# Strassen products of the FFN input projection: one joint high/low matmul in the first product, high and low weight parts in one tile, a separate slot pool for the sum sets, and a smaller DMA scratch

A Trainium2 kernel in Tile, reviewed for correctness before it was run.

## The reference

~~~python
import math
import jax, jax.numpy as jnp
from jax import lax
import numpy as np
D_MODEL = 2048
BATCH = 1
SEQ = 256
DEPTH = 2
N_REC = DEPTH // 2
N_ATTN = DEPTH - N_REC
LRU_WIDTH = D_MODEL
LRU_BLOCKS = 8
LRU_BLOCK_W = LRU_WIDTH // LRU_BLOCKS
CONV_WIDTH = 4
LRU_C = 8.0
HEAD_DIM = 64
N_HEADS = D_MODEL // HEAD_DIM
N_KV_HEADS = N_HEADS // 8
GROUP = N_HEADS // N_KV_HEADS
WINDOW = 128
BLOCK = 128
D_FF = ((8 * D_MODEL // 3 + 255) // 256) * 256
NORM_EPS = 1e-6
NEG_INF = -1e30
kernel_name = "yoco_rglru_swa_sink_hybrid"
def rms_norm(x, g):
    x32 = x.astype(jnp.float32)
    y = x32 * lax.rsqrt(jnp.mean(x32 * x32, axis=-1, keepdims=True) + NORM_EPS)
    return (y * g.astype(jnp.float32)).astype(x.dtype)
def swiglu_ffn(x, g, w_in, w_out):
    h = rms_norm(x, g)
    gate, up = jnp.split(h @ w_in, 2, axis=-1)
    return x + (jax.nn.silu(gate) * up) @ w_out
def causal_depthwise_conv(x, w, b):
    c = x.shape[-1]
    y = lax.conv_general_dilated(
        x, w[:, None, :], window_strides=(1,), padding=[(CONV_WIDTH - 1, 0)],
        dimension_numbers=("NWC", "WIO", "NWC"), feature_group_count=c)
    return y + b
def block_diag_linear(x, w, b):
    bsz, s, wd = x.shape
    xg = x.reshape(bsz, s, LRU_BLOCKS, LRU_BLOCK_W)
    y = jnp.einsum("bsnc,ncd->bsnd", xg, w).reshape(bsz, s, wd)
    return y + b
def rg_lru(xb, w_rg, b_rg, w_ig, b_ig, lam):
    r = jax.nn.sigmoid(block_diag_linear(xb, w_rg, b_rg).astype(jnp.float32))
    i = jax.nn.sigmoid(block_diag_linear(xb, w_ig, b_ig).astype(jnp.float32))
    log_a = -LRU_C * r * jax.nn.softplus(-lam.astype(jnp.float32))
    a = jnp.exp(log_a)
    u = jnp.sqrt(-jnp.expm1(2.0 * log_a)) * (i * xb.astype(jnp.float32))
    def combine(left, right):
        a_l, u_l = left
        a_r, u_r = right
        return a_l * a_r, a_r * u_l + u_r
    _, h = lax.associative_scan(combine, (a, u), axis=1)
    return h.astype(xb.dtype)
def recurrent_block(x, g, w_in, conv_w, conv_b, w_rg, b_rg, w_ig, b_ig, lam, w_out):
    h = rms_norm(x, g)
    y_branch, x_branch = jnp.split(h @ w_in, 2, axis=-1)
    xb = causal_depthwise_conv(x_branch, conv_w, conv_b)
    hs = rg_lru(xb, w_rg, b_rg, w_ig, b_ig, lam)
    return x + (hs * jax.nn.gelu(y_branch)) @ w_out
def shared_kv(x, g, w_kv, k_g):
    bsz, s, _ = x.shape
    nblk = s // BLOCK
    h = rms_norm(x, g)
    k, v = jnp.split(h @ w_kv, 2, axis=-1)
    k = rms_norm(k.reshape(bsz, s, N_KV_HEADS, HEAD_DIM), k_g)
    v = v.reshape(bsz, s, N_KV_HEADS, HEAD_DIM)
    def band(t):
        t = t.reshape(bsz, nblk, BLOCK, N_KV_HEADS, HEAD_DIM)
        prev = jnp.concatenate([jnp.zeros_like(t[:, :1]), t[:, :-1]], axis=1)
        return jnp.concatenate([prev, t], axis=2)
    return band(k), band(v)
def window_mask(nblk):
    q_pos = jnp.arange(BLOCK)[:, None] + BLOCK
    k_pos = jnp.arange(2 * BLOCK)[None, :]
    rel = q_pos - k_pos
    band_ok = (rel >= 0) & (rel < WINDOW)
    exists = (jnp.arange(nblk)[:, None, None] > 0) | (k_pos[None] >= BLOCK)
    return band_ok[None] & exists
def attn_block(x, g, w_q, q_g, sinks, w_o, k_band, v_band):
    bsz, s, _ = x.shape
    nblk = s // BLOCK
    h = rms_norm(x, g)
    q = rms_norm((h @ w_q).reshape(bsz, s, N_KV_HEADS, GROUP, HEAD_DIM), q_g)
    q = q.reshape(bsz, nblk, BLOCK, N_KV_HEADS, GROUP, HEAD_DIM)
    scores = jnp.einsum("bnqhgd,bnkhd->bnhgqk", q, k_band,
                        preferred_element_type=jnp.float32) * (1.0 / math.sqrt(HEAD_DIM))
    mask = window_mask(nblk)[None, :, None, None, :, :]
    scores = jnp.where(mask, scores, NEG_INF)
    sink = jnp.broadcast_to(
        sinks.astype(jnp.float32).reshape(N_KV_HEADS, GROUP)[None, None, :, :, None, None],
        scores.shape[:-1] + (1,))
    probs = jax.nn.softmax(jnp.concatenate([scores, sink], axis=-1), axis=-1)[..., :-1]
    out = jnp.einsum("bnhgqk,bnkhd->bnqhgd", probs.astype(v_band.dtype), v_band)
    return x + out.reshape(bsz, s, N_HEADS * HEAD_DIM) @ w_o
def setup_inputs(seed: int = 0) -> dict:
    key = jax.random.key(seed)
    ks = jax.random.split(key, 24)
    f32 = jnp.float32
    def nrm(k, shape, fan_in):
        return jax.random.normal(k, shape, f32) * (fan_in ** -0.5)
    def gain(k, shape):
        return 1.0 + 0.02 * jax.random.normal(k, shape, f32)
    def bias(k, shape):
        return 0.01 * jax.random.normal(k, shape, f32)
    a8 = jax.random.uniform(ks[13], (N_REC, LRU_WIDTH), f32, 0.9, 0.999)
    s_lam = a8 ** (1.0 / LRU_C)
    lru_lambda = jnp.log(s_lam) - jnp.log1p(-s_lam)
    return {
        "x": jax.random.normal(ks[0], (BATCH, SEQ, D_MODEL), f32),
        "norm1_g": gain(ks[1], (DEPTH, D_MODEL)),
        "norm2_g": gain(ks[2], (DEPTH, D_MODEL)),
        "ffn_w_in": nrm(ks[3], (DEPTH, D_MODEL, 2 * D_FF), D_MODEL),
        "ffn_w_out": nrm(ks[4], (DEPTH, D_FF, D_MODEL), D_FF),
        "lru_w_in": nrm(ks[5], (N_REC, D_MODEL, 2 * LRU_WIDTH), D_MODEL),
        "lru_conv_w": nrm(ks[6], (N_REC, CONV_WIDTH, LRU_WIDTH), CONV_WIDTH),
        "lru_conv_b": bias(ks[7], (N_REC, LRU_WIDTH)),
        "lru_w_rg": nrm(ks[8], (N_REC, LRU_BLOCKS, LRU_BLOCK_W, LRU_BLOCK_W), LRU_BLOCK_W),
        "lru_b_rg": bias(ks[9], (N_REC, LRU_WIDTH)),
        "lru_w_ig": nrm(ks[10], (N_REC, LRU_BLOCKS, LRU_BLOCK_W, LRU_BLOCK_W), LRU_BLOCK_W),
        "lru_b_ig": bias(ks[11], (N_REC, LRU_WIDTH)),
        "lru_lambda": lru_lambda,
        "lru_w_out": nrm(ks[12], (N_REC, LRU_WIDTH, D_MODEL), LRU_WIDTH),
        "kv_norm_g": gain(ks[14], (D_MODEL,)),
        "w_kv": nrm(ks[15], (D_MODEL, 2 * N_KV_HEADS * HEAD_DIM), D_MODEL),
        "k_norm_g": gain(ks[16], (HEAD_DIM,)),
        "w_q": nrm(ks[17], (N_ATTN, D_MODEL, N_HEADS * HEAD_DIM), D_MODEL),
        "q_norm_g": gain(ks[18], (N_ATTN, HEAD_DIM)),
        "sinks": 0.5 * jax.random.normal(ks[19], (N_ATTN, N_HEADS), f32),
        "w_o": nrm(ks[20], (N_ATTN, N_HEADS * HEAD_DIM, D_MODEL), N_HEADS * HEAD_DIM),
    }
def reference(x, norm1_g, norm2_g, ffn_w_in, ffn_w_out, lru_w_in, lru_conv_w, lru_conv_b,
              lru_w_rg, lru_b_rg, lru_w_ig, lru_b_ig, lru_lambda, lru_w_out,
              kv_norm_g, w_kv, k_norm_g, w_q, q_norm_g, sinks, w_o):
    k_band = None
    v_band = None
    for layer in range(DEPTH):
        if layer < N_REC:
            i = layer
            x = recurrent_block(x, norm1_g[layer], lru_w_in[i], lru_conv_w[i], lru_conv_b[i],
                                lru_w_rg[i], lru_b_rg[i], lru_w_ig[i], lru_b_ig[i],
                                lru_lambda[i], lru_w_out[i])
        else:
            if layer == N_REC:
                k_band, v_band = shared_kv(x, kv_norm_g, w_kv, k_norm_g)
            j = layer - N_REC
            x = attn_block(x, norm1_g[layer], w_q[j], q_norm_g[j], sinks[j], w_o[j],
                           k_band, v_band)
        x = swiglu_ffn(x, norm2_g[layer], ffn_w_in[layer], ffn_w_out[layer])
    return x
_drawn_inputs = setup_inputs
def setup_inputs(seed=0):
    import zlib
    import numpy as np
    out = dict(_drawn_inputs(seed))
    spreads = {}
    factors = {'norm1_g': 4.498,
     'norm2_g': 2.81,
     'lru_b_rg': 8.0,
     'lru_b_ig': 8.0,
     'kv_norm_g': 8.0,
     'k_norm_g': 8.0,
     'q_norm_g': 8.0,
     'sinks': 33.924}
    for name, (base, spread) in spreads.items():
        noise = np.random.default_rng([zlib.crc32(name.encode()), seed]).standard_normal(out[name].shape)
        drawn = base * np.exp(spread * noise) if base else spread * noise
        out[name] = __import__('jax').numpy.asarray(drawn.astype(out[name].dtype))
    for name, factor in factors.items():
        out[name] = (out[name] * factor).astype(out[name].dtype)
    return out
~~~

## The kernel before

This version passed the check below.

Parts that the change does not touch are left out, as marked.

~~~python
import math
from collections import deque
from contextlib import ExitStack
import numpy as np
import concourse.bacc as bacc
import concourse.bass as bass
import concourse.tile as tile
from concourse import mybir
from concourse.bass_utils import run_bass_kernel_spmd
F32 = mybir.dt.float32
F32R = mybir.dt.float32r
AF = mybir.ActivationFunctionType
ALU = mybir.AluOpType
P = 128
D = 2048
T = 256
DFF = 5632
ND = D // P
NH = DFF // P
HD = 64
EPS = 1e-6
NEG = -1e30
GK = math.sqrt(2.0 / math.pi)
C_N1A, C_N2A, C_N1B, C_N2B, C_KVG = 0, 16, 32, 48, 64
C_CW, C_CB, C_BR, C_BI, C_LAM = 80, 144, 160, 176, 192
C_GK, C_GQ, C_SINK = 208, 209, 210
NPAR = 210 + 64
K_ONE, K_BLK, K_ID = 0, 128, 256
K_HS, K_MASK = 384, 416
K_PREV, K_OWN = 416 + 384, 416 + 512
NCON = 416 + 640
class Val:
    def __init__(self, ap=None):
        self.ap = ap
        self.ready = False
class Trunk:
    LD = 4
    LC = 3
    ORDER = "x0 x1 x2 g0 x3 g1 y0 g2 g3 y1 g4 g5 y2 g6 g7 y3"
    NORM0 = 4
    NORM = 6
    VISIT = 3
    MISC = 5
    SPARE = 500.0
    LATER = (740.0, 900.0, 1000.0)
    DEBT = 2500.0
    WARM = 15
    SYNC = (0, 2, 5)
    RUNS = 3
    DVE_TICK = 640.0
    ACT_TICK = 800.0
    NS = 4
    AHEAD = 8
    OWN = 2
    LS = 2
    SPACE = 14
    def __init__(self, ctx, tc, dram):
        self.tc, self.nc, self.d = tc, tc.nc, dram
        nc = self.nc
        const = ctx.enter_context(tc.tile_pool(name="const", bufs=1))
        psum = ctx.enter_context(tc.tile_pool(name="psum", bufs=1, space=bass.MemoryType.PSUM))
        tmp = ctx.enter_context(tc.tile_pool(name="tmp", bufs=1))
        self.tmp = tmp
        self.par = const.tile([P, NPAR], F32, name="par")
        self.con = const.tile([P, NCON], F32, name="con")
        self.cc = const.tile([P, 32], F32, name="cc")
        self.x = [const.tile([P, 4, T], F32, name=f"x{i}") for i in range(4)]
        self.slots = deque(range(58))
        self.spool = const
        self.held = {}
        self.raw = [const.tile([P, 1024], F32, name=f"raw{i}") for i in range(4)]
        self.hi = [const.tile([P, 1024], F32R, name=f"hi{i}") for i in range(4)]
        self.lo = [const.tile([P, 1024], F32R, name=f"lo{i}") for i in range(4)]
        self.banks = deque(psum.tile([P, 512], F32, name=f"b{i}") for i in range(8))
        self.misc = 0
        self.started = False
        self.xin = 0
        self.other = None
        self.summing = False
        self.opening = None
        self.sets = None
        self.runs = 0
        self.since = 0
        self.hold = False
        self.tmps = deque(const.tile([P, T], F32, name=f"t{i}") for i in range(4))
        self.halves = deque(const.tile([P, T], F32, name=f"h{i}") for i in range(8))
        self.rstd = [const.tile([P, T + 2], F32, name=f"rstd{i}") for i in range(2)]
        self.acc = const.tile([P, T], F32, name="acc")
        self.sq = deque(const.tile([P, T], F32, name=f"sq{i}") for i in range(2))
        self.jobs = []
        self.bg = deque()
        self.tick = -2 * self.LD
        self.dve = 0.0
        self.act = 0.0
# ... lines 95 to 99 left out
    def a(self, out, in_, func=AF.Copy, **kw):
        self.act += 100 + 0.833 * self._n(out)
        self.nc.scalar.activation(out, in_, func, **kw)
    def pe(self, ns):
        self.dve -= ns
        self.act -= ns
    def tt(self, out, a, b, op):
        self.dve += 69 + 1.042 * self._n(out)
        self.nc.vector.tensor_tensor(out, a, b, op)
    def stt(self, out, a, s, b, op0, op1):
        self.dve += 69 + 1.042 * self._n(out)
        self.nc.vector.scalar_tensor_tensor(out, a, s, b, op0, op1)
    def ts(self, out, a, s1, s2, op0, op1=None):
        self.dve += 69 + 0.6 * self._n(out)
        if op1 is None:
            self.nc.vector.tensor_scalar(out, a, s1, None, op0)
        else:
            self.nc.vector.tensor_scalar(out, a, s1, s2, op0, op1)
    def rcp(self, out, a):
        self.dve += 69 + 8.4 * self._n(out)
        self.nc.vector.reciprocal(out, a)
    def slot(self, dt=F32R):
        i = self.slots.popleft()
        s = self.spool.tile([P, 2 * T], dt, tag=f"s{i}", name=f"s{i}")
        self.held[id(s)] = (i, s)
        return s
    def free(self, s):
        self.slots.append(self.held.pop(id(s))[0])
    def half(self):
        if self.halves:
            return self.halves.popleft()
        s = self.slot(F32)
        h = s[:, 0:T]
        self.held[id(h)] = (s, h)
        return h
    def free_half(self, h):
        if id(h) in self.held:
            self.free(self.held.pop(id(h))[0])
        else:
            self.halves.append(h)
    def t(self):
        b = self.tmps.popleft()
        self.tmps.append(b)
        return b
    def bank(self):
        return self.banks.popleft()
    def free_bank(self, b):
        self.banks.append(b)
    def room(self):
        return self.misc < self.MISC and self.banks
    def mbank(self):
        self.misc += 1
        return self.banks.popleft()
    def free_mbank(self, b):
        self.misc -= 1
        self.banks.append(b)
    def spawn(self, gen):
        self.bg.append([self.tick, gen])
    def _step(self, task):
        try:
            w = next(task[1])
            if w:
                task[0] = self.tick + w
            return True
        except StopIteration:
            self.bg.remove(task)
            return False
    def run_bg(self):
        self.dve = min(max(self.dve - self.DVE_TICK, -self.SPARE), self.DEBT)
# ... lines 169 to 177 left out
    def need(self, v):
        while not v.ready:
            self.hold = False
            for task in list(self.bg):
                self._step(task)
# ... lines 183 to 189 left out
    def load(self, i):
# ... lines 191 to 198 left out
            dma(self.x[0][:, 1:2, :], self.d["x"][:, 1:2, :])
            dma(raw[:, 512:1024], src[:, 512:1024])
        elif i == 1:
            dma(raw[:, 0:512], src[:, 0:512])
            dma(raw[:, 512:1024], src[:, 512:1024])
        else:
            dma(raw, src)
        if len(self.jobs[i]) > 2:
            self.sums(i)
        if i == 0:
            self.xin = 2
        elif i % 2 and i < ND - 1:
            dma(self.x[(i + 1) // 4][:, (i + 1) % 4:(i + 1) % 4 + 2, :], self.d["x"][:, i + 1:i + 3, :])
            self.xin = i + 3
        elif i == 8:
            dma(self.par[:, C_N1A + 16:NPAR], self.d["par"][:, C_N1A + 16:NPAR])
        elif i == 10:
            dma(self.con, self.d["con"])
    def sums(self, i):
        raw, tt = self.raw[i % 4], self.nc.gpsimd.tensor_tensor
        if not self.sets:
            self.sets = deque([self.slot(F32), self.slot(F32)] + [self.slot() for _ in range(4)] for _ in range(2))
        s = self.sets.popleft()
        self.sets.append(s)
        self.jobs[i][2]["set"] = s
        b = raw[:, :].rearrange("p (b t) -> p b t", b=4)
        two = lambda q: q.rearrange("p (b t) -> p b t", b=2)
        tt(two(s[0][:, :]), b[:, 0:3:2, :], b[:, 1::-1, :], ALU.subtract)
        tt(s[1][:, 0:T], raw[:, 2 * T:3 * T], s[0][:, 0:T], ALU.subtract)
        tt(s[1][:, T:2 * T], raw[:, 3 * T:4 * T], s[1][:, 0:T], ALU.subtract)
    def split_sums(self, i):
        if len(self.jobs[i]) > 2:
            s = self.jobs[i][2]["set"]
            for z, a, b in ((s[0], s[2], s[3]), (s[1], s[4], s[5])):
                with self.tc.issue_after(self.behind[0]):
                    self.nc.scalar.activation(a, z, AF.Copy)
                with self.tc.issue_after(self.behind[1]):
                    self.nc.vector.tensor_tensor(b, z, a.bitcast(F32), ALU.subtract)
            self.dve += 1400
            self.act += 1200
    def split(self, i):
        raw, hi, lo = self.raw[i % 4], self.hi[i % 4], self.lo[i % 4]
        if len(self.jobs[i]) > 2:
            q = slice(T, 1024)
            high = self.nc.scalar.activation(hi[:, q], raw[:, q], AF.Copy)
            low = self.nc.vector.tensor_tensor(lo[:, q], raw[:, q], hi[:, q].bitcast(F32), ALU.subtract)
            self.behind = [self.ins(high), self.ins(low)]
            return
        n = 512 if i < 3 else 1024
        for c in range(0, 1024, n):
            q = slice(c, c + n)
            high = self.ins(self.nc.scalar.activation(hi[:, q], raw[:, q], AF.Copy))
            if i == 1:
                self.opening = high
            low = self.nc.vector.tensor_tensor(lo[:, q], raw[:, q], hi[:, q].bitcast(F32), ALU.subtract)
            self.behind = [high, self.ins(low)]
    def warm(self):
        z = self.lo[3]
        self.nc.vector.memset(z[:, 0:T].bitcast(F32), 0.0)
        p = self.bank()
        for _ in range(self.WARM):
            self.nc.tensor.matmul(p[:, 0:T], z[:, 0:P], z[:, 0:T], start=True, stop=True)
        self.free_bank(p)
    def stream(self):
        n = len(self.jobs)
        self.warm()
        for i in range(-self.LD, n):
            self.tick = 2 * i
            if i + self.LD < n:
                self.load(i + self.LD)
            if 0 <= i + self.LC < n:
                self.split(i + self.LC)
            if 0 <= i + self.LS < n:
                self.split_sums(i + self.LS)
            if i >= 0:
                self.jobs[i][1](self.hi[i % 4], self.lo[i % 4])
            else:
                self.half_tick()
            self.run_bg()
        self.drain()
    PARTS = {"h": (1, 0, 2 * T), "a": (1, 0, T), "b": (1, T, 2 * T), "l": (0, 0, T)}
    def products(self, todo, st, hi, lo, x2, last, keep=False, paired=False):
        ps, begun = st["ps"], st["begun"]
        rest, half, n = list(todo), len(todo) // 2, 0
        ticked = False
        while rest:
            if not ticked and n >= half and not (self.since == 0 and rest[0][2] == "h"):
                self.half_tick()
                ticked = True
            if self.other is not None:
                self.runs = self.RUNS
            if not keep and self.runs and rest[0][2] != "h":
                left = set(rest)
                run = [(k, f) for k in range(2) for f in range(4) if ps[f][1] and (k, f, "a") in left
                       and (k, f, "b") in left][:3]
                new = ps[rest[0][1]][1] and ps[rest[0][1]][2] not in begun
                due = self.other is not None or self.since % 3 == 1 and self.since > 3
                if len(run) == 3 and (new or due and ps[run[0][1]][2] in begun):
                    self.runs -= 1
                    rest = [(k, f, "h") for k, f in run] + [q for q in rest if q[:2] not in run or q[2] == "l"]
            k, f, p = rest.pop(0)
            n += 1 + (p == "h")
            self.since = 0 if p == "h" else self.since + 1
            high, c0, c1 = self.PARTS[p]
            w = (hi if high else lo)[:, k * 512 + f * P:k * 512 + f * P + P]
            args = (ps[f][0][:, 0:c1 - c0], w, x2[k][:, c0:c1])
            kw = dict(start=ps[f][2] not in begun, stop=last and all(q[1] != f for q in rest), skip_group_check=paired)
            if self.other is not None and p == "h":
                with self.tc.issue_after(self.other):
                    self.nc.tensor.matmul(*args, **kw)
            else:
                self.nc.tensor.matmul(*args, **kw)
            self.other = None
            begun.add(ps[f][2])
    def pe_other(self, *args, **kw):
        f = kw.pop("f", self.nc.tensor.matmul)
        if self.other is None:
            self.other = self.ins(f(*args, **kw))
        else:
            with self.tc.issue_after(self.other):
                self.other = self.ins(f(*args, **kw))
    @staticmethod
    def ins(i):
        return getattr(i, "ins", i)
    def group(self, src, nk, xs, done, last=False, sync=(), paired=False, jobs=None, packed=False):
        st = {}
        jobs = self.jobs if jobs is None else jobs
        both = [(k, f) for k in range(2) for f in range(4)]
        for c in range(nk // 2):
            def mm(hi, lo, c=c):
                if c == 0:
                    if paired:
                        ps = [self.bank() for _ in range(2)]
                        st["ps"] = [(ps[f // 2][:, f % 2 * T:f % 2 * T + T], False, f // 2, f % 2) for f in range(4)]
                        st["bank"] = ps
                    elif packed:
                        ps = [self.bank() for _ in range(3)]
                        st["ps"] = [(ps[0], True, 0, 1), (ps[1], True, 1, 1)]
                        st["ps"] += [(ps[2][:, f * T:f * T + T], False, 2, f) for f in range(2)]
                        st["bank"] = ps
                    else:
                        ps = [self.bank() for _ in range(4)]
                        st["ps"] = [(p, bool(sync) and f < 2, f, 1) for f, p in enumerate(ps)]
                        st["bank"] = ps
                    st["begun"] = set()
                    self.hold = self.hold and (packed or paired == 1)
                elif packed and c == 1:
                    self.hold = False
                elif c >= nk // 2 - (1 if packed else 2) and not paired:
                    self.hold = True
                x2 = [self.need(xs[2 * c + kt]) for kt in range(2)]
                keep = not self.started
                if keep:
                    self.started = True
                    todo = [(k, f, p) for k in range(2) for q in ("ab", "l") for f in range(4)
                            for p in ("h" if q == "ab" and k == 0 and f < 2 else q)]
                elif c == nk // 2 - 1:
                    todo = [(k, f, p) for f in range(4) for k in range(2) for p in "abl"]
                else:
                    if c in sync:
                        self.runs = max(self.runs, 1)
                    two = [f for f in range(4) if st["ps"][f][1]]
                    one = [f for f in range(4) if f not in two]
                    order = [(one, "ab"), (one, "l")] + [(two, q) for q in (("ab", "l") if c == 0 else ("l", "ab"))]
                    todo = [(k, f, p) for g, q in order for k in range(2) for f in g for p in q]
                self.products(todo, st, hi, lo, x2, c == nk // 2 - 1, keep, bool(paired or packed))
                if last:
                    for q in x2:
                        self.free(q)
                if c == nk // 2 - 1:
                    done([(p, two, st["bank"][b] if last_of else None) for p, two, b, last_of in st["ps"]])
            jobs.append((src(c), mm))
    def strassen(self, src, xs, forms, done, last, left):
        st = {}
        jobs = []
        for c in range(ND // 2):
            part = {}
            def mm(hi, lo, c=c, part=part):
                if c == 0:
                    st["ps"] = [self.bank() for _ in range(4)]
                    st["begun"] = set()
                ps = st["ps"]
                x2 = [self.need(xs[2 * c + kt]) for kt in range(2)]
                fh, fl = self.need(forms[c])
                A = lambda kt, b: tuple(x2[kt][:, q + b * P:q + b * P + P] for q in (0, T))
                S = lambda n: tuple(q[:, n * P:n * P + P] for q in (fh, fl))
                B = lambda n: tuple(q[:, n * T:n * T + T] for q in (hi, lo))
                s = part["set"]
                t1, t3, t2, t4 = (tuple(s[n + q][:, h * T:h * T + T] for q in (0, 1)) for n in (2, 4) for h in range(2))
                todo = [(0, 0, A(0, 0), B(1)), (1, 1, A(1, 0), B(3)), (1, 0, S(1), t2), (2, 0, S(0), t1),
                        (2, 1, S(2), t3), (3, 0, S(3), B(2)), (3, 1, A(1, 1), t4)]
                if 0 < c < ND // 2 - 1:
                    todo = [todo[q] for q in (0, 1, 5, 3, 4, 2, 6)]
                if self.other is not None:
                    self.runs = self.RUNS
                    self.other = None
                for n, (b, h, w, m) in enumerate(todo):
                    if n == 4:
                        self.half_tick()
                    for i, j in ((0, 0), (0, 1), (1, 0)):
                        self.nc.tensor.matmul(ps[b][:, h * T:h * T + T], w[i], m[j], start=b not in st["begun"],
                                              stop=c == ND // 2 - 1 and i == 1, skip_group_check=True)
                        st["begun"].add(b)
                        self.since += 1
                left[0] -= 1
                if last and c == ND // 2 - 1:
                    for q in self.sets:
                        for t in q:
                            self.free(t)
                    self.sets = None
                if last:
                    for q in (fh, fl):
                        self.free(q)
                if c == ND // 2 - 1:
                    done(ps)
            jobs.append((src(c), mm, part))
        return jobs
    def form(self, c, col, out):
        while len(self.slots) < self.SPACE:
            yield 1
        g, z = self.slot(F32), self.slot(F32)
        for h in range(2):
            k = 2 * c + h
# ... lines 422 to 424 left out
        tt = self.nc.gpsimd.tensor_tensor
        tt(s[0], a21, a22, ALU.add)
        tt(s[2], a11, a21, ALU.subtract)
        tt(s[1], s[0], a11, ALU.subtract)
        tt(s[3], a12, s[1], ALU.subtract)
        yield 3
        fh, fl = self.slot(), self.slot()
        self.a(fh, z)
        self.tt(fl, z, fh.bitcast(F32), ALU.subtract)
        self.free(g)
        self.free(z)
        out[c].ap = (fh, fl)
        out[c].ready = True
        yield
    def pull(self, bank, o=None, r=None):
        ps, two, free = bank
        o = self.half() if o is None else o
        if two:
            t = self.t()
            self.a(t, ps[:, T:2 * T])
            self.tt(o, ps[:, 0:T], t, ALU.add)
            if r is not None:
                self.tt(o, o, r, ALU.mult)
        elif r is not None:
            self.tt(o, ps[:, 0:T], r, ALU.mult)
        else:
            self.a(o, ps[:, 0:T])
        if free is not None:
# ... lines 453 to 457 left out
    def gained(self, k, gains):
        xt = self.x[k // 4][:, k % 4, :]
        for col, vals, *_ in gains:
            g = self.par[:, col + k:col + k + 1]
            s = self.slot()
            if k in (2, 3) and self.opening is not None:
                with self.tc.issue_after(self.opening):
                    self.a(s[:, 0:T], xt, scale=g)
            else:
                self.a(s[:, 0:T], xt, scale=g)
            self.stt(s[:, T:2 * T], xt, g, s[:, 0:T].bitcast(F32), ALU.mult, ALU.subtract)
            vals[k].ap = s
            vals[k].ready = True
    def prep_tile(self, k, gains):
        self.gained(k, gains)
        yield
        yield from self.squares(k)
    def squares(self, k):
        xt = self.x[k // 4][:, k % 4, :]
        sq = self.sq.popleft()
        self.sq.append(sq)
        if k == 0:
            self.a(self.acc, xt, AF.Square)
        else:
            self.a(sq, xt, AF.Square)
            self.tt(self.acc, self.acc, sq, ALU.add)
        yield
    def rsqrt(self, y, m, t):
# ... lines 486 to 488 left out
        self.tt(t, t, m, ALU.mult)
        self.ts(t, t, -0.5, 1.5, ALU.mult, ALU.add)
        self.tt(y, y, t, ALU.mult)
    def norm(self, r, wait=NORM):
# ... lines 493 to 497 left out
        one = self.con[:, K_ONE:K_ONE + P]
        self.pe_other(ps[:, 0:T], one, self.acc, start=True, stop=True)
        n = T
        if r:
            n = T + 2
            for b in range(2):
                self.pe_other(ps[:, T + b:T + b + 1], self.acc[:, b * P:(b + 1) * P],
                              self.con[:, K_ONE:K_ONE + 1], start=True, stop=True)
        yield 1
        y, m, t = (q[:, 0:n] for q in (self.rstd[r], self.nm, self.nt))
        self.ts(m, ps[:, 0:n], 1.0 / D, EPS, ALU.mult, ALU.add)
        self.free_mbank(ps)
        self.rsqrt(y, m, t)
        self.rv[r].ready = True
    def residual(self, g, ps, gains, r, out=None):
        for f in range(4):
            xt = self.x[g][:, f, :]
            p, two, free = ps[f]
            self.tt(xt, xt, p[:, 0:T], ALU.add)
            if two:
                t = self.t()
                self.a(t, p[:, T:2 * T])
                self.tt(xt, xt, t, ALU.add)
            if free is not None:
                self.free_bank(free)
# ... lines 523 to 539 left out
        self.spawn(task())
    def project(self, w, nk, xs, gains, r, out=None, late=False):
        first = [[], []]
        for g in range(4):
# ... lines 544 to 546 left out
            if late and g < 2:
                self.group(src, nk, xs, done, paired=1 + g, jobs=first[g])
                if g:
                    self.jobs += [j for both in zip(*first) for j in both]
            else:
                self.group(src, nk, xs, done, g == 3, () if out is not None and g == 3 else self.SYNC)
    def ffn(self, l, xs, forms, r, gains, rn, out=None):
        hid = [Val() for _ in range(NH)]
        w = self.d[f"ffn_in{l}"]
        one = self.con[:, K_ID:K_ID + P]
        turns, ordinary = [], []
        left = [self.NS * ND // 2]
        def later(g, s):
            while left[0]:
                yield 1
            for h in range(2):
                while len(self.slots) < 2:
                    yield 1
                q = self.slot()
                self.split_act(q, s[:, h * T:h * T + T])
                hid[2 * g + h].ap = q
                hid[2 * g + h].ready = True
                yield
            self.free(s)
        for g in range(self.NS):
            def fast(ps, g=g):
                c1, U, V = self.t(), self.slot(F32), self.slot(F32)
                two = lambda q: q.rearrange("p (b t) -> p b t", b=2)
                twice = lambda q: q.unsqueeze(1).broadcast_to([P, 2, T])
                self.a(c1, ps[0][:, 0:T])
                self.tt(two(U[:, :]), two(ps[1][:, :]), twice(c1[:, :]), ALU.add)
                self.tt(two(V[:, :]), two(ps[2][:, :]), twice(U[:, 0:T]), ALU.add)
                self.tt(U[:, 0:T], ps[2][:, 0:T], V[:, T:2 * T], ALU.add)
                self.tt(V, ps[3], V, ALU.add)
                for b in ps:
                    self.free_bank(b)
                def task():
                    while not self.rv[r].ready:
                        yield 1
                    rs = [self.rstd[r][:, T + b:T + b + 1] for b in range(2)]
                    for q, s in ((U, 0), (V, 1)):
                        self.a(q[:, T:2 * T], q[:, T:2 * T], AF.Silu, scale=rs[s])
                    yield
                    for q, k, s in ((V, U, 0), (U, V, 1)):
                        self.stt(q[:, 0:T], q[:, 0:T], rs[s], k[:, T:2 * T], ALU.mult, ALU.mult)
                    yield 4
                    while not self.room():
                        yield 1
                    p = self.mbank()
                    for h in range(2):
                        for b, q in enumerate((V, U)):
                            self.pe_other(p[:, h * T + b * P:h * T + b * P + P], q[:, h * P:h * P + P], one,
                                          f=self.nc.tensor.transpose)
                    yield 1
                    self.free(U)
                    self.free(V)
                    s = self.slot(F32)
                    self.a(s, p)
                    self.free_mbank(p)
# ... lines 606 to 609 left out
        for g in range(self.NS, NH // 2):
            def done(ps, g=g):
                rs = self.rstd[r][:, 0:T]
                early = not self.rv[r].ready
                v = [self.pull(p, r=None if early else rs) for p in ps]
                def task():
                    while not self.rv[r].ready:
                        yield 1
                    both = None
                    for h in range(2):
# ... lines 620 to 625 left out
                        if both is not None or h == 0 and left[0]:
                            if h == 0:
                                both = self.slot(F32)
                            self.tt(both[:, h * T:h * T + T], ga, up, ALU.mult)
                            self.free_half(ga)
# ... lines 631 to 633 left out
                        self.tt(ga, ga, up, ALU.mult)
                        while not self.slots:
                            yield 1
                        s = self.slot()
                        self.split_act(s, ga)
                        self.free_half(ga)
                        self.free_half(up)
                        hid[2 * g + h].ap = s
                        hid[2 * g + h].ready = True
                        yield
                    if both is not None:
                        yield from later(g, both)
                self.spawn(task())
            self.group(lambda c, g=g: w[g, c], ND, xs, done, g == NH // 2 - 1, self.SYNC,
                       paired=2 * (g <= (self.OWN + 1) * self.NS), jobs=ordinary)
        n = len(turns)
# ... lines 650 to 655 left out
    def decay(self):
# ... lines 657 to 661 left out
        self.a(u, u, AF.Exp, scale=-1.0)
        self.ts(q, u, 2.0, None, ALU.add)
        self.rcp(q, q)
        self.tt(s, u, q, ALU.mult)
        self.tt(w, s, s, ALU.mult)
        self.ts(z, w, 1.0 / 15, 1.0 / 13, ALU.mult, ALU.add)
        for d in (11, 9, 7, 5, 3, 1):
            self.tt(z, z, w, ALU.mult)
            self.ts(z, z, 1.0 / d, None, ALU.add)
        self.tt(z, z, s, ALU.mult)
        self.ts(w, la, -1.0, 0.0, ALU.mult, ALU.max)
        self.stt(z, z, 2.0, w, ALU.mult, ALU.add)
        self.ts(cc[:, 0:16], z, -8.0, None, ALU.mult)
        self.ts(cc[:, 16:32], z, -4.0, None, ALU.mult)
    def scaled(self, o, bank):
        if self.rv[0].ready:
            self.pull(bank, o, self.rstd[0][:, 0:T])
        else:
            self.late.append(o)
            self.pull(bank, o)
    def rescale(self):
# ... lines 683 to 688 left out
    def lru(self, gains, rn):
# ... lines 690 to 737 left out
        def gates(n):
            def mm(hi, lo):
                x2 = [self.need(xb[2 * n + kt]) for kt in range(2)]
                ps = [self.bank() for _ in range(2)]
# ... lines 742 to 766 left out
        def recur(v):
            A = lambda s: s[:, 0:T]
            B = lambda s: s[:, T:2 * T]
# ... lines 770 to 839 left out
    def kv(self, xs, r, gains):
# ... lines 841 to 846 left out
        def done(ps):
# ... lines 848 to 851 left out
            def task():
# ... lines 853 to 872 left out
                for j in range(2):
                    A, B = (sl[j][:, h * T:(h + 1) * T] for h in range(2))
# ... lines 875 to 897 left out
        for c in range(8):
            def mm(hi, lo, c=c):
                if c == 0:
                    st["ps"] = [self.bank() for _ in range(4)]
# ... lines 902 to 938 left out
    def attn(self, xs, r, gains, rn):
# ... lines 940 to 1007 left out
        def pairs():
            A = B = C = None
            n = 0
            while n < ND or A or B or C:
# ... lines 1012 to 1054 left out
                A, B, C = nextA, C, None
                if new:
                    sc = [self.slot(F32) for _ in range(2)]
                    yield from softmax(new[0], new[2], ps, sc)
                    C = (new[0], sc)
# ... lines 1060 to 1062 left out
        for g in range(4):
            def done(ps, g=g):
# ... lines 1065 to 1069 left out
                def task():
# ... lines 1071 to 1086 left out
                    for f in range(4):
                        self.pe_other(p[32 * f:32 * f + 32, 0:T], con[:, K_HS:K_HS + 32], v[f][:, T:2 * T],
                                      start=True, stop=True)
                    h = self.half()
                    self.a(h, p[:, 0:T])
                    self.summing = False
                    yield
                    yield 1
                    for b in range(2):
                        self.pe_other(p[:, T + b * P:T + b * P + P], h[:, b * P:b * P + P], one, f=nc.tensor.transpose)
                    self.free_half(h)
                    yield 1
                    rr, m, t = (self.rrs[g][:, 16 * i:16 * i + 16] for i in range(3))
                    for b in range(2):
                        self.ts(m[:, 8 * b:8 * b + 8], p[:, T + b * P:T + b * P + P:16], r2[:, b:b + 1], EPS,
                                ALU.mult, ALU.add)
                    self.free_mbank(p)
                    for q in v:
# ... lines 1105 to 1110 left out
                    for f in range(4):
                        todo.append((4 * g + f, qs[f], rr))
                    if g == 0:
                        self.spawn(pairs())
                    yield
                self.spawn(task())
            self.group(lambda c, g=g: w[g, c], ND, xs, done, g == 3, self.SYNC, packed=True)
        self.project(self.d["w_o"], ND, at, gains, rn, late=True)
    def run(self):
        nc, d = self.nc, self.d
        const = self.tmp
        self.nm = const.tile([P, T + 2], F32, name="nm")
        self.nt = const.tile([P, T + 2], F32, name="nt")
        self.r2 = const.tile([P, 2], F32, name="r2")
        self.rrs = [const.tile([P, 48], F32, name=f"rr{i}") for i in range(4)]
        self.rv = {i: Val() for i in range(4)}
        self.rstd = {0: self.rstd[0], 1: self.rstd[1], 2: self.rstd[0], 3: self.rstd[1]}
        vals = lambda: [Val() for _ in range(ND)]
        self.xs0, x1, xk, x2, x3 = (vals() for _ in range(5))
        def first():
            for k in range(ND):
                while k >= self.xin:
                    yield 1
# ... lines 1134 to 1137 left out
            self.opening = None
            for k in range(ND - 2, ND):
                yield from self.squares(k)
            yield from self.norm(0, self.NORM0)
            self.decay()
        self.spawn(first())
        f1, f3 = ([Val() for _ in range(ND // 2)] for _ in range(2))
        self.lru([(C_N2A, x1, f1)], 1)
        self.ffn(0, x1, f1, 1, [(C_KVG, xk)], 2)
# ... lines 1147 to 1175 left out
def kernel(x, norm1_g, norm2_g, ffn_w_in, ffn_w_out, lru_w_in, lru_conv_w, lru_conv_b,
           lru_w_rg, lru_b_rg, lru_w_ig, lru_b_ig, lru_lambda, lru_w_out,
           kv_norm_g, w_kv, k_norm_g, w_q, q_norm_g, sinks, w_o):
    arr = {}
    arr["x"] = np.ascontiguousarray(np.asarray(x)[0].T.reshape(ND, P, T).transpose(1, 0, 2))
    par = [feat(norm1_g[0]), feat(norm2_g[0]), feat(norm1_g[1]), feat(norm2_g[1]), feat(kv_norm_g)]
    par += [feat(lru_conv_w[0][j]) for j in range(4)]
    par += [feat(lru_conv_b[0]), feat(lru_b_rg[0]), feat(lru_b_ig[0]), feat(lru_lambda[0])]
    par += [np.tile(k_norm_g, 2)[:, None], np.tile(q_norm_g[0], 2)[:, None]]
    sk = np.asarray(sinks)[0].reshape(16, 1, 2)
    par += [np.tile(np.tile(sk, (1, 2, 1)).reshape(1, 64), (P, 1))]
    arr["par"] = np.ascontiguousarray(np.concatenate([np.asarray(p) for p in par], axis=1))
    arr["con"] = constants()
    arr["lru_in"] = tiles(lru_w_in[0])
    g = np.stack([np.asarray(lru_w_rg)[0], np.asarray(lru_w_ig)[0]], axis=1)
    arr["gate"] = np.ascontiguousarray(g.reshape(8, 2, 2, P, 256).transpose(0, 3, 1, 2, 4)).reshape(8, P, 1024)
    arr["lru_out"] = tiles(lru_w_out[0])
    arr["kv"] = tiles(w_kv)[0]
    arr["w_q"] = tiles(w_q[0])
    arr["w_o"] = tiles(w_o[0])
    for l in range(2):
        wi = np.asarray(ffn_w_in)[l].reshape(D, 2, NH, P).transpose(0, 2, 1, 3).reshape(D, 2 * DFF)
        arr[f"ffn_in{l}"] = quarters(tiles(wi), Trunk.NS)
        arr[f"ffn_out{l}"] = tiles(ffn_w_out[l])
    nc = bacc.Bacc("TRN2", target_bir_lowering=False, num_devices=1)
    dram = {n: nc.dram_tensor(f"in_{n}", v.shape, F32, kind="ExternalInput").ap() for n, v in arr.items()}
    dram["out"] = nc.dram_tensor("out_y", (P, ND, T), F32, kind="ExternalOutput").ap()
    with tile.TileContext(nc) as tc:
        with ExitStack() as ctx:
            trunk = Trunk(ctx, tc, dram)
            trunk.run()
    r = run_bass_kernel_spmd(nc, [{f"in_{n}": v for n, v in arr.items()}], core_ids=[0])
    y = r.results[0]["out_y"]
    return np.ascontiguousarray(y.transpose(1, 0, 2).reshape(1, D, T).transpose(0, 2, 1))
~~~

## The change

The first Strassen product multiplies the same stationary high part by the high and the low weights in two 256-column matmuls. The high and low parts now lie in one tile per buffer, so a single 512-column matmul can stream both; the two halves of bank 0 are added when the bank is drained. The eight split-sum slots get their own pool, and shrinking the DMA scratch from 16 KiB to 2 KiB per partition pays for the seven extra slots.

~~~diff
--- before.py
+++ after.py
@@ -49,8 +49,11 @@
     RUNS = 3
     DVE_TICK = 640.0
     ACT_TICK = 800.0
     NS = 4
+    SLOTS = 57
+    ODD = 8
+    SCRATCH = 2048
     AHEAD = 8
     OWN = 2
     LS = 2
     SPACE = 14
@@ -64,14 +67,17 @@
         self.par = const.tile([P, NPAR], F32, name="par")
         self.con = const.tile([P, NCON], F32, name="con")
         self.cc = const.tile([P, 32], F32, name="cc")
         self.x = [const.tile([P, 4, T], F32, name=f"x{i}") for i in range(4)]
-        self.slots = deque(range(58))
+        self.slots = deque(range(self.SLOTS))
+        self.odd = deque(range(self.SLOTS, self.SLOTS + self.ODD))
         self.spool = const
         self.held = {}
         self.raw = [const.tile([P, 1024], F32, name=f"raw{i}") for i in range(4)]
-        self.hi = [const.tile([P, 1024], F32R, name=f"hi{i}") for i in range(4)]
-        self.lo = [const.tile([P, 1024], F32R, name=f"lo{i}") for i in range(4)]
+        self.parts = [const.tile([P, 2, 1024], F32R, name=f"part{i}") for i in range(4)]
+        self.hi, self.lo = ([q[:, h, :] for q in self.parts] for h in range(2))
+        for i in self.odd:
+            const.tile([P, 2 * T], F32R, tag=f"s{i}", name=f"s{i}")
         self.banks = deque(psum.tile([P, 512], F32, name=f"b{i}") for i in range(8))
         self.misc = 0
         self.started = False
         self.xin = 0
@@ -117,15 +123,16 @@
             self.nc.vector.tensor_scalar(out, a, s1, s2, op0, op1)
     def rcp(self, out, a):
         self.dve += 69 + 8.4 * self._n(out)
         self.nc.vector.reciprocal(out, a)
-    def slot(self, dt=F32R):
-        i = self.slots.popleft()
+    def slot(self, dt=F32R, odd=False):
+        i = (self.odd if odd else self.slots).popleft()
         s = self.spool.tile([P, 2 * T], dt, tag=f"s{i}", name=f"s{i}")
         self.held[id(s)] = (i, s)
         return s
     def free(self, s):
-        self.slots.append(self.held.pop(id(s))[0])
+        i = self.held.pop(id(s))[0]
+        (self.slots if i < self.SLOTS else self.odd).append(i)
     def half(self):
         if self.halves:
             return self.halves.popleft()
         s = self.slot(F32)
@@ -216,9 +223,9 @@
             dma(self.con, self.d["con"])
     def sums(self, i):
         raw, tt = self.raw[i % 4], self.nc.gpsimd.tensor_tensor
         if not self.sets:
-            self.sets = deque([self.slot(F32), self.slot(F32)] + [self.slot() for _ in range(4)] for _ in range(2))
+            self.sets = deque([self.slot(F32), self.slot(F32)] + [self.slot(F32R, True) for _ in range(4)] for _ in range(2))
         s = self.sets.popleft()
         self.sets.append(s)
         self.jobs[i][2]["set"] = s
         b = raw[:, :].rearrange("p (b t) -> p b t", b=4)
@@ -270,8 +277,9 @@
                 self.split(i + self.LC)
             if 0 <= i + self.LS < n:
                 self.split_sums(i + self.LS)
             if i >= 0:
+                self.i = i
                 self.jobs[i][1](self.hi[i % 4], self.lo[i % 4])
             else:
                 self.half_tick()
             self.run_bg()
@@ -384,8 +392,9 @@
                 S = lambda n: tuple(q[:, n * P:n * P + P] for q in (fh, fl))
                 B = lambda n: tuple(q[:, n * T:n * T + T] for q in (hi, lo))
                 s = part["set"]
                 t1, t3, t2, t4 = (tuple(s[n + q][:, h * T:h * T + T] for q in (0, 1)) for n in (2, 4) for h in range(2))
+                pair = self.parts[self.i % 4][:, :, T:2 * T]
                 todo = [(0, 0, A(0, 0), B(1)), (1, 1, A(1, 0), B(3)), (1, 0, S(1), t2), (2, 0, S(0), t1),
                         (2, 1, S(2), t3), (3, 0, S(3), B(2)), (3, 1, A(1, 1), t4)]
                 if 0 < c < ND // 2 - 1:
                     todo = [todo[q] for q in (0, 1, 5, 3, 4, 2, 6)]
@@ -394,9 +403,14 @@
                     self.other = None
                 for n, (b, h, w, m) in enumerate(todo):
                     if n == 4:
                         self.half_tick()
-                    for i, j in ((0, 0), (0, 1), (1, 0)):
+                    if n == 0:
+                        self.nc.tensor.matmul(ps[0][:, :].rearrange("p (b t) -> p b t", b=2), w[0], pair,
+                                              start=c == 0, stop=c == ND // 2 - 1, skip_group_check=True)
+                        st["begun"].add(0)
+                        self.since = 0
+                    for i, j in ((0, 0), (0, 1), (1, 0))[2 * (n == 0):]:
                         self.nc.tensor.matmul(ps[b][:, h * T:h * T + T], w[i], m[j], start=b not in st["begun"],
                                               stop=c == ND // 2 - 1 and i == 1, skip_group_check=True)
                         st["begun"].add(b)
                         self.since += 1
@@ -572,9 +586,10 @@
             def fast(ps, g=g):
                 c1, U, V = self.t(), self.slot(F32), self.slot(F32)
                 two = lambda q: q.rearrange("p (b t) -> p b t", b=2)
                 twice = lambda q: q.unsqueeze(1).broadcast_to([P, 2, T])
-                self.a(c1, ps[0][:, 0:T])
+                self.a(c1, ps[0][:, T:2 * T])
+                self.tt(c1, ps[0][:, 0:T], c1, ALU.add)
                 self.tt(two(U[:, :]), two(ps[1][:, :]), twice(c1[:, :]), ALU.add)
                 self.tt(two(V[:, :]), two(ps[2][:, :]), twice(U[:, 0:T]), ALU.add)
                 self.tt(U[:, 0:T], ps[2][:, 0:T], V[:, T:2 * T], ALU.add)
                 self.tt(V, ps[3], V, ALU.add)
@@ -1196,9 +1211,10 @@
     for l in range(2):
         wi = np.asarray(ffn_w_in)[l].reshape(D, 2, NH, P).transpose(0, 2, 1, 3).reshape(D, 2 * DFF)
         arr[f"ffn_in{l}"] = quarters(tiles(wi), Trunk.NS)
         arr[f"ffn_out{l}"] = tiles(ffn_w_out[l])
-    nc = bacc.Bacc("TRN2", target_bir_lowering=False, num_devices=1)
+    nc = bacc.Bacc("TRN2", target_bir_lowering=False, num_devices=1,
+                   dynamic_dma_scratch_size=Trunk.SCRATCH)
     dram = {n: nc.dram_tensor(f"in_{n}", v.shape, F32, kind="ExternalInput").ap() for n, v in arr.items()}
     dram["out"] = nc.dram_tensor("out_y", (P, ND, T), F32, kind="ExternalOutput").ap()
     with tile.TileContext(nc) as tc:
         with ExitStack() as ctx:
~~~

## The check

The check is the build for the chip, then a run in the instruction-level simulator with its race detector on. The run must end, and the outputs must be finite and agree with the reference within bounds. The ways it can end:

A. it passes
B. a data race: two accesses to the same memory (SBUF, PSUM or DRAM) that nothing orders, a PSUM bank conflict among them
C. a semaphore race: a wait that different increments can meet, or an increment or clear that is not ordered with a wait and can change what the wait sees
D. deadlock or hang: instructions wait on each other for ever, whether the build finds the cycle, the simulator stops, or the run times out
E. NaN or inf turns up in an output or on the way
F. wrong values: finite, but they differ from the reference by more than the check allows
G. a read of memory that was never written or still holds another tile's data, or an access out of bounds
H. the build refuses the kernel: no space, an operand or instruction that the hardware rules do not allow, or a check of the builder such as low-precision accumulation
I. the chip stops the program with an error

## The review, before the run

**Joint matmul, bank 0.** `n == 0` is always `(0, 0, A(0, 0), B(1))`, because the permutation for middle trips keeps index 0 first. `pair = self.parts[self.i % 4][:, :, T:2 * T]` is exactly `B(1)` of `hi` and `lo`. `self.i` is set immediately before the job is called with `self.hi[i % 4]`, so the buffers match.
- The output is 2 x 256 fp32, which is one full bank.
- At `c == 0`, `start` clears the bank and writes all 512 columns. Later trips accumulate in both halves.
- The slice `[2 * (n == 0):]` leaves only `(1, 0)`, with `start=False` because 0 is in `begun`. The high-high, high-low and low-high terms therefore each occur once.

**Stop flag.** On the last trip the joint matmul carries `stop=True`, and `(1, 0)` then adds to columns 0:T. The Trainium skill's PSUM page says the last flag behaves like plain accumulation. Both matmuls pass `skip_group_check=True`. Bank 1 already continued after a stop in the earlier version, for its other half.

**Drain of bank 0.** ScalarE copies `ps[0][:, T:2 * T]` to `c1`, then VectorE adds `ps[0][:, 0:T]` to it. That is one PSUM input per VectorE instruction. The dependency through `c1` orders the two readers, and `free_bank` follows both.

**Merged tiles.** `split` writes `hi[:, T:1024]` and `lo[:, T:1024]` for Strassen jobs, so `pair` reads only written bytes. `B(0)` is never used there. The write for job i+3 reuses the buffer of job i-1, whose matmuls were traced one trip earlier. Any coarser overlap tracking on the shared tile would only add waits. Slicing a view again is already done with `ps[f][0][:, 0:c1 - c0]`.

**SBUF space.** Eight 4 KiB tiles become four 8 KiB tiles, with no net change. Slots go from 58 to 57 + 8 = 65, which adds 7 x 2048 = 14336 bytes. The scratch gives back 16384 - 2048 = 14336. The sum therefore fits wherever the old one did. The scratch serves descriptors of GpSimd-issued DMAs, and the visible GpSimd work is `tensor_tensor` only. The queue behind `dma` is in a hidden part.

**Slot counts.**
- During Strassen the sets now take 4 general slots instead of 12, leaving 53 where there were 46.
- The eight odd slots are exactly 2 sets x 4. They return through `i < self.SLOTS` when the last Strassen job frees the sets, in time for the second FFN.
- Outside Strassen there is one general slot fewer. Near the end of the ordinary groups, 16 inputs plus 42 hidden tiles would be 58, one above 57.
- That path waits with `while not self.slots: yield 1`, or `len(self.slots) < 2` in `later`. The last group frees two inputs per trip, so the wait ends.
- In the first FFN's output projection, 44 hidden tiles plus 12 new gained tiles make 56 before the last group's frees. This fits by one.
- `slot()` in `half` and `gained` is unguarded. The LRU and attention peaks are partly hidden, but a rough count stays below 57.

**Unwritten first tiles.** The loop over `self.odd` makes tiles that are never accessed. A slot is assigned at first write, so these should take none and the later tile of the tag should not wait on them. This is unusual and relies on the release of an untouched tile being harmless.

**Scheduling state.** `since = 0` alters the order of later products and which `a` and `b` pairs become one 512-column `h` matmul. `start` is computed from `begun` at issue, so in any order the first matmul issued on a bank is the one that starts it. The `issue_after` edges still point to earlier instructions.

**fp32r rules.** Odd slots are written as F32R by `activation` and `tensor_tensor`. The `warm` memset covers the same bytes as before. The moving operand has unit inner step and 512 columns, the limit on the skill's TensorE page.

**Least trusted place:** the space arithmetic, meaning the 2 KiB scratch together with the untouched odd tiles and the 57-slot margin.

A 79%, B 2%, C 1%, D 4%, E 1%, F 3%, G 2%, H 7%, I 1%

Forecast: A.

## The result

The version passed the check. It also gave the right result on a Trainium2 chip.

## Which parts matter

Each of these was run through the same check:

- the change without its part at lines 388 to 398 (from `todo = [(0, 0, A(0, 0), B(1)), (1, 1, A(1, 0), B(3)), (1, 0, S(1), t2)`) of the kernel before: gave wrong values ("output 0 (1, 256, 2048): relative error 1.690e+00 (under 2e-2 is asked for); farthest at (0, 0, 46): -453.1674499511719 for -13.378202438354492")

## Why

The evidence points most firmly at the pairing of the joint matmul with the new drain. The drain now reads all of bank 0: `self.a(c1, ps[0][:, T:2 * T])` and then `self.tt(c1, ps[0][:, 0:T], c1, ALU.add)`. That is right only if columns T:2*T hold a sum of this group, or zeros.

In the kernel before, no product of the Strassen list used half 1 of bank 0. The joint matmul writes `ps[0][:, :].rearrange("p (b t) -> p b t", b=2)`, both halves, on every trip.

The run with the part at lines 388 to 398 left out gave a relative error of 1.690e+00. The reading that fits is that the old loop fills only columns 0:T. The drain then adds whatever the bank held before, because a starting matmul clears bits and not data. Which earlier use left those numbers is not shown.

The sum itself is kept right by three lines.
- `pair = self.parts[self.i % 4][:, :, T:2 * T]` names the same bytes as `B(1)`, because `self.hi` and `self.lo` are views of the same tile.
- `self.i = i` stands directly before the job call.
- The slice `[2 * (n == 0):]` leaves only `(1, 0)` of the three terms. With all three left in, the high-high and high-low terms would be counted twice (not run).

The start flag is the finer point. At c == 0 the joint matmul starts the bank, and `st["begun"].add(0)` comes before the `(1, 0)` matmul computes `start=b not in st["begun"]`. Without that line, `(1, 0)` would start the bank a second time at c == 0. It would overwrite the high-high term and clear the bits of the upper half, so the next trip would overwrite the high-low term too (not run). The early `stop=True` on the last trip does no harm. The Trainium skill's PSUM page says that flag acts as plain accumulation.

The bytes that `pair` reads are written: `split` fills columns T:1024 of both parts for jobs that have a set. Trip i splits job i+3, which reuses the buffer of job i-1, and that job's matmuls were traced on the trip before. Tile orders the write behind those reads.

The two readers of bank 0 in the drain are ordered through `c1`, which ScalarE writes and VectorE reads. `free_bank` follows both, and the next user of the bank waits for them.

Space closes exactly in the figures at hand. Slots rise from 58 to 57 + 8, seven more at 2048 bytes, or 14336. A scratch of 2048 in place of 16384 also frees 14336. The eight odd slots are two sets of four. `free` sends each index back to its own deque, so the second FFN finds all eight. The pass shows that the general pool of 57 never came up empty at a bare `popleft`. The eight untouched tiles made in the constructor were accepted by the build and did not block their tags.

Not settled: no run took the slot split, the odd pool or the scratch size apart, so nothing shows how much room is left in either. The merged tile was not run without the joint matmul's drain. What the untouched tiles do to the placement of slots is not shown, nor is any gain in time.

## On a chip

The run on a Trainium2 chip gave the right result, so in that run a 2 KiB scratch was enough for this kernel; the code shown does not say whether it issues any DMA from GpSimd. The Trainium skill's page on debugging hangs names too many descriptors for that carveout as a cause of hangs; how near this kernel comes to it rests on nothing shown.

## The review in hindsight

The forecast was right. The deciding step was the product count: "The high-high, high-low and low-high terms therefore each occur once", together with "`start` clears the bank and writes all 512 columns". The run with the products part left out bears on exactly this place: once the upper half of bank 0 is no longer written, the new drain gives wrong values.

The review checked the drain for engine order and input count but did not say outright that it depends on the joint matmul. It put its least trust in the space arithmetic instead. Nothing in the build or the runs contradicted that arithmetic, though no run tested it alone.

One step was weaker than its wording: "a rough count stays below 57" was given without the numbers for the LRU and attention phases. The pass confirms the outcome, not the margin.

## What to carry to other kernels

When a drain begins to read a part of a PSUM bank that earlier versions left alone, find the matmul of the same group that writes it on the first trip; the start flag clears bits, not data, and stale finite numbers raise no alarm here beyond the comparison. When one wide matmul replaces two of a list of terms, count each term once and check that the bookkeeping for the start flag is updated before the next matmul on that bank reads it.
